# A change to a kernel

A Trainium2 kernel in raw Bass. Each change is traced through the code before it is run; then its result is given, and at the end why.

## The inputs

From the reference program:

~~~python
D_MODEL = 1024
BATCH = 1
SEQ = 256
DEPTH = 2
DEC_BATCH = 8
DEC_SEQ = 8
PAST_LEN = 256
PAGE_SIZE = 128
N_A = (DEPTH + 1) // 2
N_C = DEPTH // 2
D_A = D_MODEL // 2
H_A = 4
DH_A = D_A // H_A
MLSTM_CHUNK = 64
D_B = D_MODEL // 2
CONV_GROUPS = 8
CONV_W = 3
A_SPLITS = (D_A, 2 * D_A, 3 * D_A, 4 * D_A, 4 * D_A + H_A, 4 * D_A + 2 * H_A,
            4 * D_A + 2 * H_A + D_B, 4 * D_A + 2 * H_A + 2 * D_B)
A_COLS = 4 * D_A + 2 * H_A + 3 * D_B
H_C = 8
DH_C = D_MODEL // (2 * H_C)
D_C = 2 * H_C * DH_C
Q_BLOCK = 128
ROPE_THETA = 10000.0
N_MEM = 256
H_M = 4
DH_M = D_MODEL // H_M
N_GROUPS = 4
E_PER_GROUP = 8
TOP_K_IN_GROUP = 2
D_FF_EXPERT = D_MODEL // 4
EPS = 1e-6
kernel_name = "hybrid_mlstm_shortconv_diffattn_hmoe_step"
~~~

The reference program's inputs, by name, type and shape:

~~~text
x_prompt: float32 [1, 256, 1024]
x_sample: float32 [8, 8, 1024]
state_mlstm_C: float32 [1, 8, 4, 128, 128]
state_mlstm_n: float32 [1, 8, 4, 128]
state_mlstm_m: float32 [1, 8, 4]
state_conv: float32 [1, 8, 2, 512]
cache_k: float32 [1, 20, 128, 8, 2, 64]
cache_v: float32 [1, 20, 128, 8, 128]
page_table: int32 [8, 2]
cache_mem_k: float32 [2, 8, 256, 4, 256]
cache_mem_v: float32 [2, 8, 256, 4, 256]
mem_prompt: float32 [1, 256, 1024]
norm_mix_g: float32 [2, 1024]
norm_mem_g: float32 [2, 1024]
norm_ffn_g: float32 [2, 1024]
final_norm_g: float32 [1024]
w_in_a: float32 [1, 1024, 3592]
gate_b_a: float32 [1, 2, 4]
head_norm_g_a: float32 [1, 512]
conv_w_b: float32 [1, 3, 512]
w_out_a: float32 [1, 1024, 1024]
w_qkv_c: float32 [1, 1024, 3072]
lambda_c: float32 [1, 4, 64]
subln_g_c: float32 [1, 128]
w_out_c: float32 [1, 1024, 1024]
w_mem_q: float32 [2, 1024, 1024]
w_mem_k: float32 [2, 1024, 1024]
w_mem_v: float32 [2, 1024, 1024]
w_mem_o: float32 [2, 1024, 1024]
w_router_g: float32 [2, 1024, 4]
b_router_g: float32 [2, 4]
w_router_e: float32 [2, 1024, 32]
b_router_e: float32 [2, 32]
w_exp_gate: float32 [2, 4, 8, 1024, 256]
w_exp_up: float32 [2, 4, 8, 1024, 256]
w_exp_down: float32 [2, 4, 8, 256, 1024]
~~~

## The kernel

This version passes the check below. Parts that the changes do not touch are left out, as marked.

~~~python
import math
import numpy as np
D = 1024
KD = D // 128
NP, NB, NI = 256, 8, 8
NS = NB * NI
T = NP + NS
HA, HC, HM = 4, 8, 4
PAST, PAGE = 256, 128
NG, EPG = 4, 8
NE = NG * EPG
EPS = 1e-6
WSCALE = 64.0
# ... lines 14 to 17 left out
NPAIR = NE // 2
ROUNDS = T // CAP
TILES = ((0, 128), (128, 128), (256, 64))
CONST = {}
_at = 0
for _n, _w in (("ident", 128), ("rot", 128), ("fold_pair", 64), ("fold_heads", 64), ("cos", T), ("sin", T),
               ("rank_g", 4), ("rank_e", 8), ("map_pair", 1), ("map_heads", 1), ("map_slot", 1)):
# ... lines 25 to 27 left out
MASK = {}
_at = 0
for _n, _w in (("m_tri", 128), ("m_samp", 64), ("m_pair", 64), ("m_new", 512), ("seg", T), ("segneg", T)):
# ... lines 31 to 38 left out
        at, w = CONST[name] if name in CONST else MASK[name]
# ... lines 40 to 80 left out
UNIT = {}
_at = 0
for _n, _w in STREAM:
# ... lines 84 to 89 stand in the diff
    c[:, NSLOT:] = np.arange(128)[:, None] < np.arange(128)[None]
    return c
def build(nc, a, o):
# ... lines 93 to 95 left out
    F32, F16, BF16, I32 = mybir.dt.float32, mybir.dt.float16, mybir.dt.bfloat16, mybir.dt.int32
    ALU, ACT, AX = mybir.AluOpType, mybir.ActivationFunctionType, mybir.AxisListType
    ds = bass.ds
    ctx = ExitStack()
    ctx.enter_context(nc.allow_non_contiguous_dma("small vectors and strided outputs"))
    def sb(name, shape, dt=F32):
        return ctx.enter_context(nc.sbuf_tensor(name, shape, dt))
    def sem(name):
# ... lines 104 to 107 left out
    ones = sb("ones", [128, 128])
    epsc = sb("epsc", [128, 2])
    vecs = sb("vecs", [NVEC, 128])
# ... lines 111 to 119 stand in the diff
    mkv = sb("mkv", [128, 2, 4096])
    memkT = mkv[:, :, 0:2048].rearrange("p l (k n) -> p l k n", k=KD)
    memv = mkv[:, :, 2048:4096].rearrange("p l (t n) -> p l t n", t=2)
    rstd = sb("rstd", [128, 2, T])
    brt = sb("brt", [128, 2, 36])
# ... lines 125 to 128 left out
    wrt = sb("wrt", [128, 2, KD, 36])
    roff = sb("roff", [1, ROUNDS * NE + 1], I32)
    ptab = sb("ptab", [1, 16], I32)
    NAR = (nc.sbuf_bytes_remaining - 1024) // 4
    arena = sb("arena", [128, NAR])
    ps = ctx.enter_context(nc.psum_tensor("ps", [128, 8, 512], F32))
    def const(name, rows=128):
        at, w = CONST[name]
# ... lines 137 to 139 left out
        at, w = MASK[name]
        return maskb[0:rows, at:at + w]
    def area(start, base=None):
        base = arena if base is None else base
# ... lines 144 to 165 left out
    ah, al = take(KD, T, dt=F16), take(KD, T, dt=F16)
# ... lines 167 to 207 left out
    zc = take(24, T)
# ... lines 209 to 231 left out
    lg = take(3, 36)
# ... lines 233 to 251 left out
    iota, before = rc[:, 0:NSLOT], rc[:, NSLOT:NSLOT + 128]
    xg = bx[:].rearrange("p (k c) -> p k c", k=9)
    zs = bx[:, 0:2560].rearrange("p (b c) -> p b c", b=5)
    xnh, xnl = (x.rearrange("p s n -> p (s n)")[:, 0:27 * 128].rearrange("p (i k c) -> p i k c", i=3, k=9)
                for x in (wh, wl))
# ... lines 257 to 260 left out
    sq = take(KD, T)
    names = """const_in tab_in vec_in small_in x_in gate_in cst_ready vec_ps vec_ev tr_ps tr_ev w_hi w_lo w_used
# ... lines 263 to 269 stand in the diff
        zs_act zs_dve zt_ps kt_act kt_dve bs_ps bo_ps bo_ev qp_ready padded id_in mem_hi""".split()
    S = {n: sem(n) for n in names}
    ML = [{n: sem(f"moe{l}_{n}") for n in """xe_ready up_ps sel_ps sel_ready tanh_ready h_ready ht_ps ht_ready y_ps
           y_hi y_lo chain""".split()} for l in range(2)]
    mem_in = [sem("mem_in0"), sem("mem_in1")]
    gu_in = [sem("gu_in0"), sem("gu_in1")]
    dw_in = [sem("dw_in0"), sem("dw_in1")]
    gu_used = sem("gu_used")
    dw_used = sem("dw_used")
    w_load = [sem(f"w_load{n}") for n in range(4)]
    slot_in = [sem("slot_in0"), sem("slot_in1")]
    k_in = [sem("k_in0"), sem("k_in1")]
    v_in = [sem("v_in0"), sem("v_in1"), sem("v_in2")]
    K_IN, V_IN = {}, {}
    for _k, _n in (("m0", 16), ("d", 32), ("m1", 16)):
        for _b in range(NB):
            K_IN[_k, _b] = _n + max([v for (k, b), v in K_IN.items() if b % 2 == _b % 2], default=0)
            V_IN[_k, _b] = _n + max([v for (k, b), v in V_IN.items() if b % 3 == _b % 3], default=0)
    c_out = [sem("c_out0"), sem("c_out1")]
    class Chain:
        def __init__(self, eng, name, loop):
            self.eng, self.sem, self.n = eng, name, 0
            self.lsem, self.base, self.per, self.i, self.k = loop, 0, 0, None, 0
        def __call__(self, ins):
            if self.i is None:
                self.n += 1
                ins.then_inc(self.sem, 1)
                self.eng.wait_ge(self.sem, self.n)
            else:
                self.k += 1
                ins.then_inc(self.lsem, 1)
                self.eng.wait_ge(self.lsem, self.i * self.per + (self.base + self.k))
        def enter(self, i, per):
            self.i, self.per, self.k = i, per, 0
        def leave(self, rounds):
            assert self.k == self.per, (self.k, self.per)
            self.base += rounds * self.per
            self.i = None
    block = ctx.enter_context(nc.Block())
    def cols(w, j0, n=256):
        return w.rearrange("(k p) n -> p k n", p=128)[:, :, ds(j0, n)]
    a_cols = a["w_in_a"][0]
    MATRIX = {"memk0": lambda j: cols(a["w_mem_k"][0], j * 256), "memv0": lambda j: cols(a["w_mem_v"][0], j * 256),
# ... lines 313 to 321 left out
    NPOOL = a["cache_k"].shape[1]
# ... lines 323 to 328 stand in the diff
            kk = dst.shape[1] // 2
            for h in range(2):
                if not first:
                    sp.wait_ge(S["w_lo"], u * 2 + (h - 3))
                sp.dma_start(dst[:, kk * h:kk * h + kk], src[:, kk * h:kk * h + kk]).then_inc(w_load[2 * s + h], 16)
# ... lines 334 to 374 left out
        for name, n in STREAM:
# ... lines 376 to 411 left out
            if name in ("memo0", "memo1"):
                l = int(name[-1])
                sp.wait_ge(S["bpv_ev"], B0[kind] + NB)
                sp.wait_ge(S["ppv_ev"], 4 + 12 * l)
# ... lines 416 to 420 left out
                for p in range(2, NPAIR):
                    if p + 1 < NPAIR:
# ... lines 423 to 473 stand in the diff
            for s in range(2):
                act.wait_ge(S["w_used"], i * 2 + (u0 + s + 1))
# ... lines 476 to 520 stand in the diff
        for i, src in enumerate(srcs):
            m = src.shape[-1]
            last = nc.tensor.transpose(ps[0:m, 4 + g % 4, 128 * i:128 * i + n], src, ident[0:n, 0:n])
        last.then_inc(S["tr_ps"], 1)
    def tr_dve(dve, g, dst, m, n, cnt=4):
        dve.wait_ge(S["tr_ps"], g + 1)
        src = ps[0:m, 4 + g % 4, :].rearrange("p (a b) -> p a b", a=4)[:, 0:cnt, 0:n]
        nc.vector.tensor_copy(dst, src).then_inc(S["tr_ev"], 1)
# ... lines 529 to 552 stand in the diff
            last = nc.vector.scalar_tensor_tensor(xn[:, k, :], xT[:, k, :], vec[:, v:v + 1], rstd[:, 1, :], ALU.mult,
# ... lines 554 to 560 stand in the diff
    def mlstm_pool(pool, link):
# ... lines 562 to 568 left out
    def mlstm_pool_out(pool, link):
# ... lines 570 to 575 left out
        for h in range(HA):
            pool.wait_ge(S["c_ready"], h + 1)
            pool.dma_start(o["s_C"][0, :, h].rearrange("b v k -> v b k"), c0[:, h % 2]).then_inc(c_out[h % 2], 16)
            pool.dma_start(o["p_C"][0, 0, h], cp_out[:, h, :]).then_inc(S["out_c"], 16)
            if h + 2 < HA:
                pool.wait_ge(c_out[h % 2], 16)
                pool.dma_start(c0[:, h % 2], a["state_mlstm_C"][0, :, h + 2].rearrange("b v k -> v b k")
                               ).then_inc(slot_in[h % 2], 16)
        pool.wait_ge(S["n_ready"], 1)
# ... lines 585 to 598 stand in the diff
# ... lines 599 to 603 left out
        for src in (zk, zv):
# ... lines 605 to 609 left out
        for i, (t0, n) in enumerate(TILES):
# ... lines 611 to 709 left out
        nc.scalar.activation(hstd, hstd, ACT.Exp, scale=-0.5).then_inc(S["hstd_ready"], 1)
# ... lines 711 to 731 left out
        for i, (t0, n) in enumerate(TILES):
            tr_dve(dve, G_ML + i, ktok[0:n, i, :].rearrange("p (a b) -> p a b", a=4), n, 128)
        for i, (t0, n) in enumerate(TILES):
# ... lines 735 to 840 left out
        b0, u0, C, nh, nq = c["batch0"], c["unit0"], c["c"], c["nh"], c["nq"]
# ... lines 842 to 966 left out
        b0, u0, nh, nq = c["batch0"], c["unit0"], c["nh"], c["nq"]
# ... lines 968 to 1005 left out
        V = nc.vector
        b0, u0, C, nh, nq, W = c["batch0"], c["unit0"], c["c"], c["nh"], c["nq"], c["width"]
# ... lines 1008 to 1013 left out
            V.tensor_scalar(bst[:, 0:1], bst[:, 2:3], -c["scale"], None, ALU.mult).then_inc(S["bmax_ready"], 1)
# ... lines 1015 to 1056 left out
            V.tensor_scalar(pst[:, 0, 0:nh], pst[:, 2, 0:nh], -c["scale"], None, ALU.mult
                            ).then_inc(S["pmax_ready"], 1)
# ... lines 1059 to 1102 left out
        for src in (8, 16):
# ... lines 1104 to 1134 left out
        for dst in (ktok3, vtok3):
# ... lines 1136 to 1152 left out
        for half in range(2):
# ... lines 1154 to 1160 left out
        for half in range(2):
# ... lines 1162 to 1166 left out
    NFIT = ROUNDS * NE
# ... lines 1168 to 1178 stand in the diff
            for j in range(4):
                last = nc.tensor.transpose(ps[0:n, XBANK[g], 128 * j:128 * j + 128], xn[:, 4 * half + j, t0:t0 + n],
# ... lines 1181 to 1184 left out
        for i, (t0, n) in enumerate(TILES):
# ... lines 1186 to 1190 left out
        for i, (t0, n) in enumerate(TILES):
# ... lines 1192 to 1194 left out
        for i, (t0, n) in enumerate(TILES):
            last = nc.tensor.transpose(ps[0:NE, UB, t0:t0 + n], posw[0:n, i, :], ident[0:n, 0:n])
        last.then_inc(S["pt_ps"], 1)
    def nat_part(g, x):
        i, half = g // 2, g % 2
        n = TILES[i][1]
        return (x[0:n, i, 0:KD, 64 * half:64 * half + 64],
                ps[0:n, XBANK[g], :].rearrange("p (c k) -> p k c", k=KD))
    def route_act(act, l):
        act.wait_ge(S["cleared"], 3 * l + 2)
# ... lines 1205 to 1211 stand in the diff
        nc.scalar.activation(rt[:, 15, :, 0:1], rt[:, 14, :, 0:1], ACT.Exp).then_inc(S["rexp_ready"], 1)
    def route_dve(dve, link, l):
        V = nc.vector
        def bc(x, w):
# ... lines 1216 to 1224 stand in the diff
            link(V.tensor_tensor(rt[:, at + 1, :, 0:w], x, bc(rt[:, at, :, 0:1], w), ALU.is_equal))
# ... lines 1226 to 1243 left out
                        ).then_inc(S["rexp_ready"], 1)
# ... lines 1245 to 1251 stand in the diff
        link(V.tensor_scalar(rt[:, 13, :, 1:2], rt[:, 15, :, 0:1], 1.0, 2.0, ALU.add, ALU.mult))
        link(V.tensor_tensor(rt[:, 13, :, 2:3], rt[:, 13, :, 0:1], rt[:, 13, :, 1:2], ALU.mult))
        link(V.reciprocal(rt[:, 13, :, 3:4], rt[:, 13, :, 2:3]))
        ew, both = rt[:, 20], rt[:, 21]
# ... lines 1256 to 1259 left out
        for dst, src in ((gate, ew), (amat, both)):
# ... lines 1261 to 1284 left out
        for oh, at in ((oh1, 5), (oh2, 6)):
# ... lines 1286 to 1293 left out
        M = ML[l]
# ... lines 1295 to 1312 left out
        M = ML[l]
# ... lines 1314 to 1418 left out
    def moe_act(act, l, rounds):
        M = ML[l]
        last_step = NPAIR * rounds - 1
        for half in range(2):
# ... lines 1423 to 1433 left out
        for q in range(last_step + 1):
            if q or rounds > 1:
                act.wait_ge(M["up_ps"], q + 1)
                nc.scalar.activation(th, ps[:, UB, 0:256], ACT.Tanh, scale=0.5).then_inc(M["tanh_ready"], 1)
            if q:
                y_high(q - 1, 0)
            act.wait_ge(M["ht_ps"], q + 1)
# ... lines 1441 to 1446 stand in the diff
        M = ML[l]
        link = Chain(dve, M["chain"], None)
        V = nc.vector
        last_step = NPAIR * rounds - 1
        for half in range(2):
            for k in range(1, 9, 2) if half == 0 else range(0, 9, 2):
# ... lines 1453 to 1461 left out
        for q in range(last_step + 1):
# ... lines 1463 to 1474 left out
            V.scalar_tensor_tensor(hg, ps[:, UB, 256:512], gcol, ab, ALU.mult, ALU.mult).then_inc(M["h_ready"], 1)
# ... lines 1476 to 1481 stand in the diff
        M = ML[l]
        for q in range(NPAIR * rounds):
# ... lines 1484 to 1491 left out
            for j in range(2):
                at = offset(pool, NE * (q % rounds) + 2 * (q // rounds) + j)
                nc.gpsimd.tensor_copy(xe[:, q % 2, j], xg[:, :, ds(at, CAP)]).then_inc(M["xe_ready"], 1)
    def moe(eng, l, body, *args):
        eng.wait_ge(S["off_ready"], l + 1)
        fits = eng.value_load(roff[0:1, NFIT:NFIT + 1], min_val=0, max_val=1)
        with eng.If(fits > 0):
            body(eng, l, 1, *args)
# ... lines 1500 to 1642 stand in the diff
                tr_dve(dve, g, x_nat[0:n, i, 512 * half:512 * half + 512].rearrange("p (a b) -> p a b", a=4), n, 128)
                g += 1
    def pool_rest(pool, link):
# ... lines 1646 to 1656 stand in the diff
# ... lines 1657 to 1662 left out
                       ).then_inc(S["out_p"], 16)
# ... lines 1664 to 1671 stand in the diff
# ... lines 1672 to 1675 left out
    def _(pool):
        link = None
# ... lines 1678 to 1683 stand in the diff
# ... lines 1684 to 1729 left out
    def _(pe):
        pe.wait_ge(S["id_in"], 16)
        g = G_MEM
        for i in range(2):
            pe.wait_ge(mem_in[i], 16)
            for half in range(2):
# ... lines 1736 to 1742 stand in the diff
# ... lines 1743 to 1748 left out
        for l in range(2):
# ... lines 1750 to 1756 stand in the diff
                    norm_pe(pe, 0)
                pe.wait_ge(S["w_ev"], sum(UNIT[name]))
                if l == 0 and kv == 1:
                    pe.wait_ge(S["std_ready"], 1)
                src = memkT[:, l] if kv == 0 else mvT
                for i in range(2):
                    for half in range(2):
# ... lines 1764 to 1770 stand in the diff
        link = Chain(act, S["act_chain"], None)
        act.dma_start(cst[:, 0:128], a["consts"][:, 0:128]).then_inc(S["id_in"], 16)
        for i in range(2):
            act.dma_start(mem_nat[:, i, :], a["mem_prompt"][0, 128 * i:128 * i + 128, :]).then_inc(mem_in[i], 16)
# ... lines 1775 to 1792 left out
        gemm_copy_act(act, "in_b", z[:, 16:28])
# ... lines 1794 to 1804 stand in the diff
            dve.wait_ge(S["mem_hi"], g + 1)
            nc.vector.tensor_tensor(xl[at], ps[:, 4 + g % 4, :].rearrange("p (a b) -> p a b", a=4), xh[at],
                                    ALU.subtract).then_inc(S["tr_ev"], 1)
# ... lines 1808 to 1815 left out
        for i, (t0, n) in enumerate(TILES):
# ... lines 1817 to 1821 left out
        for l in range(2):
            for kv in range(2):
# ... lines 1824 to 1827 left out
                for i in range(2):
                    for half in range(2):
                        dst = mk_out if kv == 0 else memv[:, l]
                        tr_dve(dve, g, dst[:, i, 512 * half:512 * half + 512].rearrange("p (a b) -> p a b", a=4),
# ... lines 1832 to 1845 stand in the diff
# ... lines 1846 to 1867 left out
~~~

## The check

Each version is built for the chip and then run in the instruction-level simulator with its race detector on. The run must end, and the outputs must be finite and agree with the reference within bounds. A version can fail by a data race, a semaphore race, a deadlock, NaN or inf, wrong values, a read of memory that it has not written, or a refusal by the build. The simulator fills memory that was never written with NaN and refuses most reads of bytes that still belong to an earlier tile.

## Change 1, to the kernel above

~~~diff
--- before.py
+++ after.py
@@ -84,6 +84,14 @@
     UNIT[_n] = (_at, _w)
     _at += _w
 NUNITS = _at
+IN = {}
+_at = 0
+for _n, _w in (("in_a", 2), ("out_a", 2), ("memq0", 4), ("memo0", 2), ("qkv", 4), ("out_c", 2), ("memq1", 4),
+               ("memo1", 2)):
+    IN[_n] = (_at, _w)
+    _at += _w
+SQ = {0: 0, 1: 1, 2: 5, 3: 9, 4: 11, 5: 15, 6: 19}
+XN = {0: 0, 2: 2, 5: 6, 6: 10}
 def slot_constants():
     c = np.zeros((128, NSLOT + 128), np.float32)
     c[:, :NSLOT] = np.arange(NSLOT)
@@ -111,9 +119,11 @@
     vec = sb("vec", [128, NVEC])
     xT = sb("xT", [128, KD, T])
     bx = sb("bx", [128, 9 * NSLOT])
+    rtok = sb("rtok", [128, 2, 3])
     xn = bx[:, 0:KD * T].rearrange("p (k t) -> p k t", k=KD)
     xh, xl = (bx[:, c:c + KD * T // 2].bitcast(F16).rearrange("p (k t) -> p k t", k=KD)
               for c in (KD * T, KD * T * 3 // 2))
+    bh, bl = (bx[:, c:c + KD * T // 2].bitcast(F16).rearrange("p (k t) -> p k t", k=KD) for c in (0, KD * T // 2))
     stg = sb("stg", [128, 2, 2048])
     wh = sb("wh", [128, 2, 2048], F16)
     wl = sb("wl", [128, 2, 2048], F16)
@@ -263,7 +273,7 @@
         w_ev in_hi in_lo sq_ready sum_ready std_ready xn_ready gate_ps gneg_ready gln_ready rows_ready
         kscaled bc_ps d_ready ei_ready s_ps s_ready ct_ps ct_ev q_ready vw_ready num_ps h_ready cn_ps
         c_ready n_ready hsq_ready hsum_ready hstd_ready osig_ready y_ready u_ready dve_chain act_chain
-        dve_loop rot_ps rot_cos rot_done psc_ps pmax_ready pexp_ready pfr_ready pat_ps pat_ev ppv_ps ppv_ev
+        acc_ready rot_ps rot_cos rot_done psc_ps pmax_ready pexp_ready pfr_ready pat_ps pat_ev ppv_ps ppv_ev
         kt_ps bq_ready bmax_ready bexp_ready bfr_ready bat_ps bat_ev bpv_ps bpv_ev lg_ps gexp_ready
         gsel_ready rexp_ready gate_ready rank_ps off_ready rc_in moe_done out_mem out_p out_c out_y ml_ps
         ml_ev cleared xt_ps xt_hi xt_lo posw_ready pt_ps pt_ev pk_ready gate_lo xg_ps xg_act xg_dve z_ps
@@ -323,6 +333,8 @@
     B0 = {"m0": 0, "d": NB, "m1": 2 * NB}
     def stage8(s):
         return stg[:, s].rearrange("p (k n) -> p k n", k=KD)
+    def early8(s):
+        return arena[:, 2048 * s:2048 * s + 2048].rearrange("p (k n) -> p k n", k=KD)
     @block.sync
     def _(sp):
         def load(u, s, dst, src, first=False):
@@ -423,51 +435,87 @@
                         load_up(l, p + 1)
                     load_down(l, p)
                 if l == 0:
+                    sp.wait_ge(gu_used, NPAIR - 1)
+                    for s in range(2):
+                        load(UNIT["qkv"][0] + s, s, early8(s), MATRIX["qkv"](s))
                     sp.wait_ge(dw_used, NPAIR)
-                    for s in range(2):
-                        load(UNIT["qkv"][0] + s, s, stage8(s), MATRIX["qkv"](s))
-    def split_hi(act, u, s):
+    def split_hi(act, u, s, src=None):
+        src = stg[:, s] if src is None else src
         for h in range(2):
             c = slice(1024 * h, 1024 * h + 1024)
             act.wait_ge(w_load[2 * s + h], (u - s) * 8 + 16)
-            nc.scalar.mul(wh[:, s, c], stg[:, s, c], WSCALE).then_inc(S["w_hi"], 1)
-    def split_lo(dve, u, s):
+            nc.scalar.mul(wh[:, s, c], src[:, c], WSCALE).then_inc(S["w_hi"], 1)
+    def split_lo(dve, u, s, src=None):
+        src = stg[:, s] if src is None else src
         for h in range(2):
             c = slice(1024 * h, 1024 * h + 1024)
             dve.wait_ge(S["w_hi"], u * 2 + (h + 1))
-            nc.vector.scalar_tensor_tensor(wl[:, s, c], stg[:, s, c], WSCALE, wh[:, s, c], ALU.mult,
+            nc.vector.scalar_tensor_tensor(wl[:, s, c], src[:, c], WSCALE, wh[:, s, c], ALU.mult,
                                            ALU.subtract).then_inc(S["w_lo"], 1)
     def mm3(out, s, kk, c0_, hi, lo, start, stop, width=256):
         at = kk * width + c0_
         nc.tensor.matmul(out, wh[:, s, at:at + 128], hi, start=start, stop=False)
         nc.tensor.matmul(out, wh[:, s, at:at + 128], lo, start=False, stop=False)
         return nc.tensor.matmul(out, wl[:, s, at:at + 128], hi, start=False, stop=stop)
-    def gemm_pe(pe, name, g, n=T, src=None):
+    def unit_mm(s, n, hi, lo, ks=range(KD)):
+        for j in range(2):
+            for k in ks:
+                last = mm3(ps[:, 2 * s + j, 0:n], s, k, 128 * j, hi[:, k, 0:n], lo[:, k, 0:n], k == 0, k == KD - 1)
+        return last
+    def gemm_pe(pe, name, n=T, src=None, first=0):
         u0, units = UNIT[name]
         hi, lo = (xh, xl) if src is None else src
-        if g is not None:
-            pe.wait_ge(S["in_lo"], 2 * g + 2)
         def unit(u, s):
             pe.wait_ge(S["w_lo"], u * 2 + 2)
             pe.wait_ge(S["w_ev"], u - 1)
-            for j in range(2):
-                for k in range(KD):
-                    last = mm3(ps[:, 2 * s + j, 0:n], s, k, 128 * j, hi[:, k, 0:n], lo[:, k, 0:n], k == 0,
-                               k == KD - 1)
-            last.then_inc(S["w_used"], 1)
-        start = 0
+            unit_mm(s, n, hi, lo).then_inc(S["w_used"], 1)
+        start = first // 2
         if u0 == 0:
             for s in range(2):
                 pe.wait_ge(S["w_lo"], 2 * s + 2)
-                for j in range(2):
-                    for k in range(KD):
-                        last = mm3(ps[:, 2 * s + j, 0:n], s, k, 128 * j, hi[:, k, 0:n], lo[:, k, 0:n], k == 0,
-                                   k == KD - 1)
-                last.then_inc(S["w_used"], 1)
+                unit_mm(s, n, hi, lo).then_inc(S["w_used"], 1)
             start = 1
+        if first % 2:
+            unit(u0 + first, first % 2)
+            start += 1
         with pe.Fori(start, units // 2) as i:
             for s in range(2):
                 unit(i * 2 + (u0 + s), s)
+    def fused_pe(pe, name, n, src):
+        u0, base = UNIT[name][0], IN[name][0]
+        pe.wait_ge(S["w_ev"], u0)
+        for p in range(4):
+            if p % 2 == 0:
+                pe.wait_ge(S["w_lo"], u0 * 2 + p // 2 + 1)
+            pe.wait_ge(S["in_lo"], base + p + 1)
+            last = unit_mm(0, T, *src, ks=(2 * p, 2 * p + 1))
+        last.then_inc(S["w_used"], 1)
+        sum_pe(pe, n)
+        gemm_pe(pe, name, src=src, first=1)
+    def memo_pe(pe, l):
+        u0, n = UNIT[f"memo{l}"][0], 2 + 3 * l
+        def logits(p):
+            pe.wait_ge(S["xn_ready"], XN[n] + p + 1)
+            for k in (2 * p, 2 * p + 1):
+                for i, (t0, w) in enumerate(TILES):
+                    last = nc.tensor.matmul(ps[0:w, 5, 36 * i:36 * i + 36], xn[:, k, t0:t0 + w], wrt[:, l, k, :],
+                                            start=(k == 0 and i == 0), stop=(k == KD - 1), skip_group_check=True)
+            return last
+        pe.wait_ge(S["in_lo"], sum(IN[f"memo{l}"]))
+        for i in range(4):
+            pe.wait_ge(S["w_lo"], (u0 + i) * 2 + 2)
+            pe.wait_ge(S["w_ev"], u0 + i - 1)
+            unit_mm(i % 2, T, xh, xl).then_inc(S["w_used"], 1)
+            if i:
+                logits(i - 1)
+        pe.wait_ge(S["sq_ready"], SQ[n] + 4)
+        pe.wait_ge(S["acc_ready"], 2 * n)
+        for i, (t0, w) in enumerate(TILES):
+            for c in (0, 1, 6, 7):
+                last = nc.tensor.matmul(ps[0:w, 5, 108 + i:109 + i], sq[:, c, t0:t0 + w], ones[:, 0:1], start=False,
+                                        stop=(c == 7), skip_group_check=True)
+        last.then_inc(S["sum_ready"], 1)
+        logits(3).then_inc(S["lg_ps"], 1)
     def gemm_copy_act(act, name, dst, n=T):
         u0, units = UNIT[name]
         with act.Fori(0, units // 2) as i:
@@ -476,45 +524,101 @@
                 nc.scalar.mul(dst[:, ds(i * 4 + 2 * s, 2), :], ps[:, 2 * s:2 * s + 2, 0:n],
                               1 / WSCALE).then_inc(S["w_ev"], 1)
                 split_hi(act, i * 2 + (u0 + s + 2), s)
-    def gemm_split_act(act, name, ahead=True):
+    def gemm_split_act(act, name, norm):
         u0, units = UNIT[name]
-        with act.Fori(0, units // 2 - (not ahead)) as i:
+        for s in range(2):
+            act.wait_ge(S["w_used"], u0 + s + 1)
+            split_hi(act, u0 + s + 2, s)
+            if s == 0:
+                norm_root_act(act, norm)
+        with act.Fori(1, units // 2) as i:
             for s in range(2):
                 act.wait_ge(S["w_used"], i * 2 + (u0 + s + 1))
                 split_hi(act, i * 2 + (u0 + s + 2), s)
+    def gemm_res_act(act, name, n, ahead=True):
+        u0, units = UNIT[name]
+        for i in range(units):
+            u, s, k = u0 + i, i % 2, slice(2 * i, 2 * i + 2)
+            more = ahead or i + 2 < units
+            if more and i + 1 < units:
+                act.wait_ge(S["w_used"], u + 1)
+                split_hi(act, u + 2, s)
+            act.wait_ge(S["w_ev"], u + 1)
+            if n in NFUSED:
+                for c in (2 * i, 2 * i + 1):
+                    v = NVROW[n] + c
+                    last = nc.scalar.mul(bh[:, c, :], xT[:, c, :], vec[:, v:v + 1])
+                last.then_inc(S["in_hi"], 1)
+            if more and i + 1 == units:
+                split_hi(act, u + 2, s)
+            if n == 1 and i == 2:
+                act.wait_ge(S["out_c"], 16 * 10)
+                act.wait_ge(c_out[0], 32)
+                act.wait_ge(c_out[1], 32)
+            nc.scalar.activation(sq[:, k], xT[:, k], ACT.Square).then_inc(S["sq_ready"], 1)
+    def gemm_res_dve(dve, name, n, to=None, ahead=True):
+        u0, units = UNIT[name]
+        for i in range(units):
+            u, s, k = u0 + i, i % 2, slice(2 * i, 2 * i + 2)
+            more = ahead or i + 2 < units
+            dve.wait_ge(S["w_used"], u + 1)
+            nc.vector.scalar_tensor_tensor(xT[:, k, :], ps[:, 2 * s:2 * s + 2, 0:T], 1 / WSCALE, xT[:, k, :],
+                                           ALU.mult, ALU.add).then_inc(S["w_ev"], 1)
+            if more and i + 1 < units:
+                split_lo(dve, u + 2, s)
+            if n in NFUSED:
+                dve.wait_ge(S["in_hi"], IN[to][0] + i + 1)
+                for c in (2 * i, 2 * i + 1):
+                    v = NVROW[n] + c
+                    last = nc.vector.scalar_tensor_tensor(bl[:, c, :], xT[:, c, :], vec[:, v:v + 1], bh[:, c, :],
+                                                          ALU.mult, ALU.subtract)
+                last.then_inc(S["in_lo"], 1)
+            else:
+                dve.wait_ge(S["w_ev"], u + 1)
+                for c in (2 * i, 2 * i + 1):
+                    v = NVROW[n] + c
+                    last = nc.vector.tensor_scalar(xn[:, c, :], xT[:, c, :], vec[:, v:v + 1], None, ALU.mult)
+                last.then_inc(S["xn_ready"], 1)
+            if more and i + 1 == units:
+                split_lo(dve, u + 2, s)
+    def gemm_scale_dve(dve, name, n, dst):
+        u0, units = UNIT[name]
+        r = rstd[:, 1, :].unsqueeze(1).to_broadcast([128, 2, T])
+        def scale(u, s, at):
+            nc.vector.scalar_tensor_tensor(dst[:, at, :], ps[:, 2 * s:2 * s + 2, 0:T], 1 / WSCALE, r, ALU.mult,
+                                           ALU.mult).then_inc(S["w_ev"], 1)
+        for s in range(2):
+            dve.wait_ge(S["w_used"], u0 + s + 1)
+            if s == 0:
+                split_lo(dve, u0 + 2, 0)
+                dve.wait_ge(S["std_ready"], 2 * n + 2)
+            scale(u0 + s, s, slice(2 * s, 2 * s + 2))
+            if s == 1:
+                split_lo(dve, u0 + 3, 1)
+        with dve.Fori(1, units // 2) as i:
+            for s in range(2):
+                dve.wait_ge(S["w_used"], i * 2 + (u0 + s + 1))
+                scale(i * 2 + (u0 + s), s, ds(i * 4 + 2 * s, 2))
+                split_lo(dve, i * 2 + (u0 + s + 2), s)
     def gemm_split_dve(dve, name):
         u0, units = UNIT[name]
         with dve.Fori(0, units // 2) as i:
             for s in range(2):
                 dve.wait_ge(S["w_used"], i * 2 + (u0 + s + 1))
                 split_lo(dve, i * 2 + (u0 + s + 2), s)
-    def gemm_add_dve(dve, name, ahead=True):
-        u0, units = UNIT[name]
-        def add(i, s):
-            dve.wait_ge(S["w_used"], i * 2 + (u0 + s + 1))
-            at = slice(i * 4 + 2 * s, i * 4 + 2 * s + 2) if isinstance(i, int) else ds(i * 4 + 2 * s, 2)
-            nc.vector.scalar_tensor_tensor(xT[:, at, :], ps[:, 2 * s:2 * s + 2, 0:T], 1 / WSCALE, xT[:, at, :],
-                                           ALU.mult, ALU.add).then_inc(S["w_ev"], 1)
-        with dve.Fori(0, units // 2 - (not ahead)) as i:
-            for s in range(2):
-                add(i, s)
-                split_lo(dve, i * 2 + (u0 + s + 2), s)
-        if not ahead:
-            for s in range(2):
-                add(units // 2 - 1, s)
-    def input_act(act, src, n=T, norm=None, dst=None):
+    def input_act(act, src, norm=None, dst=None):
         dst = xh if dst is None else dst
         for half in range(2):
             k = slice(4 * half, 4 * half + 4)
             if norm is not None:
-                act.wait_ge(S["xn_ready"], 2 * norm + half + 1)
-            nc.scalar.copy(dst[:, k, 0:n], src[:, k]).then_inc(S["in_hi"], 1)
-    def input_dve(dve, g, src, n=T, dst=None):
+                act.wait_ge(S["xn_ready"], XN[norm] + half + 1)
+            nc.scalar.copy(dst[:, k], src[:, k]).then_inc(S["in_hi"], 1)
+    def input_dve(dve, name, src, dst=None):
         hi, lo = (xh, xl) if dst is None else dst
         for half in range(2):
             k = slice(4 * half, 4 * half + 4)
-            dve.wait_ge(S["in_hi"], 2 * g + half + 1)
-            nc.vector.tensor_sub(lo[:, k, 0:n], src[:, k], hi[:, k, 0:n]).then_inc(S["in_lo"], 1)
+            dve.wait_ge(S["in_hi"], IN[name][0] + half + 1)
+            nc.vector.tensor_sub(lo[:, k], src[:, k], hi[:, k]).then_inc(S["in_lo"], 1)
     def tr_pe(pe, g, srcs, n):
         if g >= 4:
             pe.wait_ge(S["tr_ev"], g - 3)
@@ -529,24 +633,42 @@
     G_MEM, G_X, G_MKV, G_ML, G_DA, G_Y = 0, 4, 10, 26, 32, 44
     NVROW = {0: VEC["mix"], 1: VEC["mem"], 2: VEC["ffn"], 3: VEC["mix"] + 8, 4: VEC["mem"] + 8, 5: VEC["ffn"] + 8,
              6: VEC["final"]}
-    def norm_act(act, n, ahead=None):
-        nc.scalar.activation(sq[:], xT[:], ACT.Square).then_inc(S["sq_ready"], 1)
-        if ahead is not None:
-            for s in range(2):
-                split_hi(act, UNIT[ahead][0] + s, s)
-        norm_root_act(act, n)
+    NFUSED = (1, 3, 4)
     def norm_root_act(act, n):
         act.wait_ge(S["sum_ready"], n + 1)
         nc.scalar.activation(rstd[:, 0, :], ps[:, 4, 0:T], ACT.Ln, bias=epsc[:, 0:1],
                              scale=1.0 / D).then_inc(S["std_ready"], 1)
         act.wait_ge(S["std_ready"], 2 * n + 1)
         nc.scalar.activation(rstd[:, 1, :], rstd[:, 0, :], ACT.Exp, scale=-0.5).then_inc(S["std_ready"], 1)
+    def norm_tok_act(act, n):
+        act.wait_ge(S["sum_ready"], n + 1)
+        nc.scalar.activation(rtok[0:64, 0, 2:3], ps[0:64, 5, 110:111], ACT.Ln, bias=epsc[0:64, 0:1], scale=1.0 / D)
+        nc.scalar.activation(rtok[:, 0, 0:2], ps[:, 5, 108:110], ACT.Ln, bias=epsc[:, 0:1],
+                             scale=1.0 / D).then_inc(S["std_ready"], 1)
+        act.wait_ge(S["std_ready"], 2 * n + 1)
+        nc.scalar.activation(rtok[:, 1, :], rtok[:, 0, :], ACT.Exp, scale=-0.5).then_inc(S["std_ready"], 1)
+        act.wait_ge(S["std_ready"], 2 * n + 2)
     def norm_pe(pe, n):
-        pe.wait_ge(S["sq_ready"], n + 1)
+        pe.wait_ge(S["sq_ready"], SQ[n] + 1)
         for k in range(KD):
             last = nc.tensor.matmul(ps[:, 4, 0:T], ones[:], sq[:, k, :], start=(k == 0), stop=(k == KD - 1))
         last.then_inc(S["sum_ready"], 1)
-    def norm_dve(dve, link, n):
+    def sum_pe(pe, n):
+        pe.wait_ge(S["sq_ready"], SQ[n + 1])
+        pe.wait_ge(S["acc_ready"], 2 * n)
+        chunks = (0, 1, 4, 5) if n == 3 else (0, 1, 6, 7)
+        for c in chunks:
+            last = nc.tensor.matmul(ps[:, 4, 0:T], ones[:], sq[:, c, :], start=(c == 0), stop=(c == chunks[-1]))
+        last.then_inc(S["sum_ready"], 1)
+    def sum_pool(pool, n):
+        for i in range(2):
+            dst, src = (4 * i, 4 * i + 2) if n == 3 else (0, 2 * i + 2)
+            pool.wait_ge(S["sq_ready"], SQ[n] + i + (1 if n == 3 else 2))
+            if i:
+                pool.wait_ge(S["acc_ready"], 2 * n - 1)
+            nc.gpsimd.tensor_tensor(sq[:, dst:dst + 2], sq[:, dst:dst + 2], sq[:, src:src + 2], ALU.add
+                                    ).then_inc(S["acc_ready"], 1)
+    def norm_dve(dve, n):
         dve.wait_ge(S["std_ready"], 2 * n + 2)
         for k in range(KD):
             v = NVROW[n] + k
@@ -554,7 +676,7 @@
                                                   ALU.mult)
             if k % 4 == 3:
                 last.then_inc(S["xn_ready"], 1)
-        dve.wait_ge(S["xn_ready"], 2 * n + 2)
+        dve.wait_ge(S["xn_ready"], XN[n] + 2)
     SMALL = 16 * 4
     NVIN = 16 * (7 + 2 + 8 + 1)
     DGROUPS = ((0, 128, 0, 256), (1, 128, 256, 128), (2, 64, 384, 64))
@@ -585,14 +707,15 @@
         pool.dma_start(o["s_n"][0].rearrange("b h k -> (b h) k"), nout[0:32, :]).then_inc(S["out_c"], 16)
         pool.dma_start(o["p_n"][0, 0], nout[32:36, :]).then_inc(S["out_c"], 16)
     def mlstm_pe(pe):
-        gemm_pe(pe, "in_a", 0, src=(ah, al))
+        pe.wait_ge(S["in_lo"], 2)
+        gemm_pe(pe, "in_a", src=(ah, al))
         pe.wait_ge(S["gate_in"], 32)
         pe.wait_ge(S["tr_ev"], G_ML)
         for k in range(KD):
             last = nc.tensor.matmul(ps[0:36, 5, 0:T], wgate[:, k, :], xn[:, k, :], start=(k == 0),
                                     stop=(k == KD - 1))
         last.then_inc(S["gate_ps"], 1)
-        gemm_pe(pe, "in_b", 0, src=(ah, al))
+        gemm_pe(pe, "in_b", src=(ah, al))
         pe.wait_ge(S["small_in"], SMALL)
         for c in range(4):
             nc.tensor.transpose(ps[:, 6, 16 * c:16 * c + 16], cnat[0:16, 128 * c:128 * c + 128], ident[0:16, 0:16])
@@ -1168,11 +1291,6 @@
     XBANK = (0, 1, 2, 3, 4, 6)
     UB, Y0, Y1 = 5, 6, 7
     def route_pe(pe, l):
-        for i, (t0, n) in enumerate(TILES):
-            for k in range(KD):
-                last = nc.tensor.matmul(ps[0:n, 5, 36 * i:36 * i + 36], xn[:, k, t0:t0 + n], wrt[:, l, k, :],
-                                        start=(k == 0), stop=(k == KD - 1))
-        last.then_inc(S["lg_ps"], 1)
         for g in range(6):
             i, half = g // 2, g % 2
             t0, n = TILES[i]
@@ -1205,7 +1323,7 @@
         for g in range(6):
             dst, src = nat_part(g, xnh)
             act.wait_ge(S["xt_ps"], 6 * l + g + 1)
-            nc.scalar.copy(dst, src).then_inc(S["xt_hi"], 1)
+            nc.scalar.mul(dst, src, rtok[0:dst.shape[0], 1, g // 2:g // 2 + 1]).then_inc(S["xt_hi"], 1)
         act.wait_ge(S["gsel_ready"], l + 1)
         nc.scalar.activation(rt[:, 4, :, 0:4], rt[:, 3, :, 0:4], ACT.Exp).then_inc(S["gexp_ready"], 1)
         act.wait_ge(S["rexp_ready"], 2 * l + 1)
@@ -1216,9 +1334,11 @@
             return x.to_broadcast([128, 3, w])
         link(V.memset(lg[:, 2, :], 0.0))
         dve.wait_ge(S["lg_ps"], l + 1)
-        V.tensor_tensor(lg[:, 0:2, :], ps[:, 5, 0:72].rearrange("p (t n) -> p t n", t=2),
-                        brt[:, l, :].unsqueeze(1).to_broadcast([128, 2, 36]), ALU.add)
-        link(V.tensor_tensor(lg[0:64, 2, :], ps[0:64, 5, 72:108], brt[0:64, l, :], ALU.add))
+        dve.wait_ge(S["std_ready"], 2 * (2 + 3 * l) + 2)
+        for i, (t0, n) in enumerate(TILES):
+            last = V.scalar_tensor_tensor(lg[0:n, i, :], ps[0:n, 5, 36 * i:36 * i + 36], rtok[0:n, 1, i:i + 1],
+                                          brt[0:n, l, :], ALU.mult, ALU.add)
+        link(last)
         gl, el = lg[:, :, 0:4], lg[:, :, 4:36].rearrange("p t (g e) -> p t g e", g=4)
         def first_max(x, w, rank, at, oh):
             link(V.reduce_max(rt[:, at, :, 0:1], x, AX.X))
@@ -1245,7 +1365,8 @@
         for g in range(6):
             dst, src = nat_part(g, xnl)
             dve.wait_ge(S["xt_hi"], 6 * l + g + 1)
-            V.tensor_tensor(dst, src, nat_part(g, xnh)[0], ALU.subtract).then_inc(S["xt_lo"], 1)
+            V.scalar_tensor_tensor(dst, src, rtok[0:dst.shape[0], 1, g // 2:g // 2 + 1], nat_part(g, xnh)[0],
+                                   ALU.mult, ALU.subtract).then_inc(S["xt_lo"], 1)
         dve.wait_ge(S["gexp_ready"], l + 1)
         link(V.reduce_sum(rt[:, 13, :, 0:1], rt[:, 4, :, 0:4], AX.X))
         dve.wait_ge(S["rexp_ready"], 2 * l + 2)
@@ -1441,6 +1562,9 @@
             nc.scalar.copy(hT[:, q % 2, :], ps[:, UB, 0:256]).then_inc(M["ht_ready"], 1)
             if q:
                 y_high(q - 1, 1)
+        if l == 0:
+            for s in range(2):
+                split_hi(act, UNIT["qkv"][0] + s, s, arena[:, 2048 * s:2048 * s + 2048])
         y_high(last_step, 0)
         y_high(last_step, 1)
     def moe_dve(dve, l, rounds):
@@ -1476,6 +1600,9 @@
             if q:
                 y_low(q - 1, 0)
                 y_low(q - 1, 1)
+        if l == 0:
+            for s in range(2):
+                split_lo(dve, UNIT["qkv"][0] + s, s, arena[:, 2048 * s:2048 * s + 2048])
         y_low(last_step, 0)
         y_low(last_step, 1)
     def moe_pool(pool, l, rounds):
@@ -1500,143 +1627,141 @@
         with eng.Else():
             body(eng, l, ROUNDS, *args)
     ZT = (5, 6, 7, 0, 1)
+    ZO = (0, 2, 4, 1, 3)
+    Z_ACT, Z_DVE = (0, 4, 3), (2, 1)
     def unpack_pe(pe, l):
-        M = ML[l]
-        for i in range(5):
-            if i % 2:
-                pe.wait_ge(S["zs_dve"], 2 * l + i // 2 + 1)
+        for at, i in enumerate(ZO):
+            if i in Z_DVE:
+                pe.wait_ge(S["zs_dve"], 2 * l + Z_DVE.index(i) + 1)
             else:
-                pe.wait_ge(S["zs_act"], 3 * l + i // 2 + 1)
+                pe.wait_ge(S["zs_act"], 3 * l + Z_ACT.index(i) + 1)
             for c in range(4):
-                last = nc.tensor.transpose(ps[:, ZT[i], 128 * c:128 * c + 128], zs[:, i, 128 * c:128 * c + 128],
+                last = nc.tensor.transpose(ps[:, ZT[at], 128 * c:128 * c + 128], zs[:, i, 128 * c:128 * c + 128],
                                            ident)
             last.then_inc(S["zt_ps"], 1)
     def unpack_act(act, l):
-        M = ML[l]
         act.wait_ge(S["z_ps"], l + 1)
-        for i in (0, 2, 4):
+        for i in Z_ACT:
             nc.scalar.copy(zs[:, i, :], ps[:, i, :]).then_inc(S["zs_act"], 1)
     def unpack_dve(dve, l):
-        M = ML[l]
         dve.wait_ge(S["z_ps"], l + 1)
-        for i in (1, 3):
+        for i in Z_DVE:
             nc.vector.tensor_copy(zs[:, i, :], ps[:, i, :]).then_inc(S["zs_dve"], 1)
-        for i in range(5):
-            dve.wait_ge(S["zt_ps"], 5 * l + i + 1)
+        for at, i in enumerate(ZO):
+            dve.wait_ge(S["zt_ps"], 5 * l + at + 1)
             if i < 4:
                 x = xT[:, 4 * (i % 2):4 * (i % 2) + 4, 128 * (i // 2):128 * (i // 2) + 128]
-                z_ = ps[:, ZT[i], :].rearrange("p (c t) -> p c t", c=4)
+                z_ = ps[:, ZT[at], :].rearrange("p (c t) -> p c t", c=4)
                 last = nc.vector.tensor_tensor(x, x, z_, ALU.add)
             else:
                 x = xT[:, :, 256:T].rearrange("p (h c) t -> p h c t", h=2)
-                z_ = ps[:, ZT[i], :].rearrange("p (c h t) -> p h c t", c=4, h=2)
+                z_ = ps[:, ZT[at], :].rearrange("p (c h t) -> p h c t", c=4, h=2)
                 last = nc.vector.tensor_tensor(x, x, z_, ALU.add)
-        last.then_inc(S["moe_done"], 1)
+            if at in (2, 4):
+                last.then_inc(S["moe_done"], 1)
+    def after_moe_act(act):
+        for half in range(2):
+            act.wait_ge(S["moe_done"], half + 1)
+            for k in range(4 * half, 4 * half + 4):
+                v = NVROW[3] + k
+                last = nc.scalar.mul(xh[:, k, :], xT[:, k, :], vec[:, v:v + 1])
+                if k % 2:
+                    last.then_inc(S["in_hi"], 1)
+        for half in range(2):
+            k = slice(4 * half, 4 * half + 4)
+            nc.scalar.activation(sq[:, k], xT[:, k], ACT.Square).then_inc(S["sq_ready"], 1)
+    def after_moe_dve(dve):
+        dve.wait_ge(S["moe_done"], 2)
+        for p in range(4):
+            dve.wait_ge(S["in_hi"], IN["qkv"][0] + p + 1)
+            for k in (2 * p, 2 * p + 1):
+                v = NVROW[3] + k
+                last = nc.vector.scalar_tensor_tensor(xl[:, k, :], xT[:, k, :], vec[:, v:v + 1], xh[:, k, :],
+                                                      ALU.mult, ALU.subtract)
+            last.then_inc(S["in_lo"], 1)
     def clear_pool(pool, l):
-        M = ML[l]
         pool.wait_ge(S["w_used"], sum(UNIT[f"memo{l}"]))
         for x in (xnh, xnl):
             nc.gpsimd.memset(x[:, 0:2, KD, :], 0.0)
             nc.gpsimd.memset(x[:, 2], 0.0).then_inc(S["cleared"], 1)
-        pool.wait_ge(S["xn_ready"], 6 * l + 6)
+        pool.wait_ge(S["std_ready"], 2 * (1 + 3 * l) + 2)
         nc.gpsimd.memset(rstf[:, 0:T], 0.0).then_inc(S["cleared"], 1)
     def pe_memory(pe, l):
-        n = 1 + 3 * l
-        norm_pe(pe, n)
-        gemm_pe(pe, f"memq{l}", (2, 6)[l])
+        fused_pe(pe, f"memq{l}", 1 + 3 * l, (bh, bl))
         pe.wait_ge(S["w_ev"], sum(UNIT[f"memq{l}"]))
         attend_pe(pe, f"m{l}")
         pe.wait_ge(S["bpv_ev"], ATT[f"m{l}"]["batch0"] + 8)
-        gemm_pe(pe, f"memo{l}", (3, 7)[l])
-        norm_pe(pe, n + 1)
-        pe.wait_ge(S["xn_ready"], 2 * n + 4)
+        memo_pe(pe, l)
         route_pe(pe, l)
         moe(pe, l, moe_pe)
         unpack_pe(pe, l)
     def pe_rest(pe):
         pe.wait_ge(S["vec_in"], NVIN)
         pe_memory(pe, 0)
-        norm_pe(pe, 3)
-        gemm_pe(pe, "qkv", 4)
+        fused_pe(pe, "qkv", 3, (xh, xl))
         rope_pe(pe)
         pe.wait_ge(S["tr_ev"], G_Y)
         attend_pe(pe, "d")
         subln_pe(pe)
         pe.wait_ge(S["hstd_ready"], 3)
-        gemm_pe(pe, "out_c", 5)
+        pe.wait_ge(S["in_lo"], sum(IN["out_c"]))
+        gemm_pe(pe, "out_c")
         pe_memory(pe, 1)
         norm_pe(pe, 6)
-        pe.wait_ge(S["xn_ready"], 14)
+        pe.wait_ge(S["xn_ready"], XN[6] + 2)
         g = G_Y
         for i, (t0, n) in enumerate(TILES):
             for half in range(2):
                 tr_pe(pe, g, [xn[:, 4 * half + j, t0:t0 + n] for j in range(4)], 128)
                 g += 1
     def act_memory(act, link, l):
-        n = 1 + 3 * l
-        norm_act(act, n)
-        input_act(act, xn[:], norm=n)
-        gemm_copy_act(act, f"memq{l}", z[:, 0:8])
+        gemm_split_act(act, f"memq{l}", 1 + 3 * l)
         attend_act(act, f"m{l}")
         act.wait_ge(S["bpv_ev"], ATT[f"m{l}"]["batch0"] + 8)
         act.wait_ge(S["ppv_ev"], ATT[f"m{l}"]["unit0"] + 4)
         input_act(act, xn[:])
-        gemm_split_act(act, f"memo{l}", ahead=False)
-        act.wait_ge(S["w_ev"], sum(UNIT[f"memo{l}"]))
-        norm_act(act, n + 1)
+        gemm_res_act(act, f"memo{l}", 2 + 3 * l, ahead=False)
+        norm_tok_act(act, 2 + 3 * l)
         route_act(act, l)
         moe(act, l, moe_act)
         unpack_act(act, l)
     def act_rest(act, link):
-        act.wait_ge(S["w_ev"], sum(UNIT["out_a"]))
-        act.wait_ge(S["out_c"], 16 * 10)
-        act.wait_ge(c_out[0], 32)
-        act.wait_ge(c_out[1], 32)
         act_memory(act, link, 0)
-        act.wait_ge(S["moe_done"], 1)
-        norm_act(act, 3, "qkv")
-        input_act(act, xn[:], norm=3)
-        gemm_copy_act(act, "qkv", zc[:])
+        after_moe_act(act)
+        gemm_split_act(act, "qkv", 3)
         act.wait_ge(S["gneg_ready"], 2)
         nc.scalar.activation(lams[:, 2:4], lams[:, 0:2], ACT.Exp).then_inc(S["gln_ready"], 1)
         attend_act(act, "d")
         subln_act(act, link)
         act.wait_ge(S["y_ready"], 2)
         input_act(act, xn[:])
-        gemm_split_act(act, "out_c")
-        act.wait_ge(S["w_ev"], sum(UNIT["out_c"]))
+        gemm_res_act(act, "out_c", 4)
         act_memory(act, link, 1)
-        act.wait_ge(S["moe_done"], 2)
-        norm_act(act, 6)
+        act.wait_ge(S["moe_done"], 4)
+        nc.scalar.activation(sq[:], xT[:], ACT.Square).then_inc(S["sq_ready"], 1)
+        norm_root_act(act, 6)
     def dve_memory(dve, link, l):
-        n = 1 + 3 * l
-        norm_dve(dve, link, n)
-        input_dve(dve, (2, 6)[l], xn[:])
-        gemm_split_dve(dve, f"memq{l}")
+        gemm_scale_dve(dve, f"memq{l}", 1 + 3 * l, zc[:, 0:8])
         dve.wait_ge(S["w_ev"], sum(UNIT[f"memq{l}"]))
         attend_dve(dve, link, f"m{l}")
         dve.wait_ge(S["ppv_ev"], ATT[f"m{l}"]["unit0"] + 4)
-        input_dve(dve, (3, 7)[l], xn[:])
-        gemm_add_dve(dve, f"memo{l}", ahead=False)
-        norm_dve(dve, link, n + 1)
+        input_dve(dve, f"memo{l}", xn[:])
+        gemm_res_dve(dve, f"memo{l}", 2 + 3 * l, ahead=False)
         route_dve(dve, link, l)
         moe(dve, l, moe_dve)
         unpack_dve(dve, l)
-        dve.wait_ge(S["moe_done"], l + 1)
     def dve_rest(dve, link):
         dve_memory(dve, link, 0)
-        for s in range(2):
-            split_lo(dve, UNIT["qkv"][0] + s, s)
-        norm_dve(dve, link, 3)
-        input_dve(dve, 4, xn[:])
-        gemm_split_dve(dve, "qkv")
+        after_moe_dve(dve)
+        gemm_scale_dve(dve, "qkv", 3, zc[:])
         rope_dve(dve, link)
         attend_dve(dve, link, "d")
         subln_dve(dve, link)
-        input_dve(dve, 5, xn[:])
-        gemm_add_dve(dve, "out_c")
+        input_dve(dve, "out_c", xn[:])
+        gemm_res_dve(dve, "out_c", 4, "memq1")
         dve_memory(dve, link, 1)
-        norm_dve(dve, link, 6)
+        dve.wait_ge(S["moe_done"], 4)
+        norm_dve(dve, 6)
         g = G_Y
         for i, (t0, n) in enumerate(TILES):
             for half in range(2):
@@ -1646,11 +1771,14 @@
         pool.wait_ge(S["out_c"], 16 * 10)
         pool.wait_ge(c_out[0], 32)
         pool.wait_ge(c_out[1], 32)
-        pool.wait_ge(S["in_lo"], 8)
+        sum_pool(pool, 1)
+        pool.wait_ge(S["in_lo"], sum(IN["memo0"]))
         pool.dma_start(rc, a["slots"]).then_inc(S["rc_in"], 16)
+        sum_pool(pool, 2)
         clear_pool(pool, 0)
         moe(pool, 0, moe_pool)
-        pool.wait_ge(S["xn_ready"], 8)
+        pool.wait_ge(S["moe_done"], 2)
+        sum_pool(pool, 3)
         nc.gpsimd.memset(vtok3[:, 2, :], 0.0).then_inc(S["padded"], 1)
         pool.wait_ge(S["w_ev"], UNIT["out_c"][0])
         nc.gpsimd.memset(pb[:, T:384], 0.0).then_inc(S["padded"], 1)
@@ -1664,8 +1792,10 @@
         pool.dma_start(o["s_v"][0].rearrange("b i h d -> (b i) (h d)"), vtok3[0:64, 2, :]).then_inc(S["out_p"], 16)
         nc.gpsimd.memset(zv_dead[:, 0:2048], 0.0)
         nc.gpsimd.memset(qd, 0.0).then_inc(S["padded"], 1)
-        pool.wait_ge(S["in_lo"], 16)
+        sum_pool(pool, 4)
+        pool.wait_ge(S["in_lo"], sum(IN["memo1"]))
         pool.dma_start(rc, a["slots"]).then_inc(S["rc_in"], 16)
+        sum_pool(pool, 5)
         clear_pool(pool, 1)
         moe(pool, 1, moe_pool)
         pool.wait_ge(S["tr_ev"], G_Y + 6)
@@ -1678,6 +1808,7 @@
         nc.gpsimd.memset(ones[:], 1.0)
         nc.gpsimd.memset(wgate[:], 0.0)
         nc.gpsimd.memset(epsc[:, 0:1], EPS)
+        nc.gpsimd.memset(rtok[:], 0.0)
         nc.gpsimd.memset(epsc[:, 1:2], 1.0).then_inc(S["cst_ready"], 1)
         r = 0
         for name in ("norm_mix_g", "norm_mem_g", "norm_ffn_g"):
@@ -1736,7 +1867,7 @@
                 tr_pe(pe, g, [mem_nat[:, i, 512 * half + 128 * j:512 * half + 128 * j + 128] for j in range(4)], 128)
                 g += 1
         pe.wait_ge(S["tr_ev"], G_MEM + 4)
-        gemm_pe(pe, "memk0", None, 256)
+        gemm_pe(pe, "memk0", 256)
         pe.wait_ge(S["x_in"], 32)
         for i, (t0, n) in enumerate(TILES):
             for half in range(2):
@@ -1750,7 +1881,7 @@
             for kv in range(2):
                 name = ("memk", "memv")[kv] + str(l)
                 if l or kv:
-                    gemm_pe(pe, name, None, 256)
+                    gemm_pe(pe, name, 256)
                 if l == 0 and kv == 1:
                     pe.wait_ge(S["tr_ev"], g)
                     pe.wait_ge(S["cst_ready"], 1)
@@ -1764,7 +1895,8 @@
                         tr_pe(pe, g, [src[:, 4 * half + j, 128 * i:128 * i + 128] for j in range(4)], 128)
                         g += 1
         mlstm_pe(pe)
-        gemm_pe(pe, "out_a", 1)
+        pe.wait_ge(S["in_lo"], sum(IN["out_a"]))
+        gemm_pe(pe, "out_a")
         pe_rest(pe)
     @block.scalar
     def _(act):
@@ -1794,11 +1926,11 @@
         mlstm_act(act, link)
         act.wait_ge(S["y_ready"], 1)
         input_act(act, xn[:])
-        gemm_split_act(act, "out_a")
+        gemm_res_act(act, "out_a", 1)
         act_rest(act, link)
     @block.vector
     def _(dve):
-        link = Chain(dve, S["dve_chain"], S["dve_loop"])
+        link = Chain(dve, S["dve_chain"], None)
         for g in range(G_MEM, G_MEM + 4):
             i, half = g // 2, g % 2
             at = (slice(None), slice(4 * half, 4 * half + 4), slice(128 * i, 128 * i + 128))
@@ -1832,14 +1964,14 @@
                                128, 128)
                         g += 1
                 if kv == 1 and l == 0:
-                    norm_dve(dve, link, 0)
+                    norm_dve(dve, 0)
                 if kv == 0 and l == 1:
-                    input_dve(dve, 0, xn[:], dst=(ah, al))
+                    input_dve(dve, "in_a", xn[:], dst=(ah, al))
         gemm_split_dve(dve, "in_a")
         gemm_split_dve(dve, "in_b")
         mlstm_dve(dve, link)
-        input_dve(dve, 1, xn[:])
-        gemm_add_dve(dve, "out_a")
+        input_dve(dve, "out_a", xn[:])
+        gemm_res_dve(dve, "out_a", 1, "memq0")
         dve_rest(dve, link)
 _INS = ['x_prompt', 'x_sample', 'state_mlstm_C', 'state_mlstm_n', 'state_mlstm_m', 'state_conv', 'cache_k', 'cache_v',
         'page_table', 'cache_mem_k', 'cache_mem_v', 'mem_prompt', 'norm_mix_g', 'norm_mem_g', 'norm_ffn_g',
~~~

### Trace

1. Hunks in order.
- Tables `IN`, `SQ`, `XN` replace hand-counted semaphore targets.
- `rtok` [128,2,3] is added, and `bh`, `bl` are F16 views of words 0..2559 of `bx`, over `xn`.
- `dve_loop` is replaced by `acc_ready`. `early8` views arena words 0..4095, and the first two qkv units load there after `gu_used` >= 15.
- Gemm helpers: `split_*` take a source. `unit_mm`, `fused_pe`, `memo_pe` (banks 0-3, bank 5), `gemm_split_act`, `gemm_res_act/dve` and `gemm_scale_dve` are new or rewritten.
- Norms: `norm_tok_act` reads bank 5, `sum_pe` writes bank 4, and `sum_pool` adds within `sq`.
- Routing: logits move out of `route_pe`, and `rtok` scales `xnh`, `xnl` and the logits.
- MoE: qkv splits move before the last `y_high`/`y_low`. The unpack order becomes `ZO`, and `moe_done` gets two increments per layer.
- Callers, pool waits and the `rtok` memset follow.

2. Do the tables match the increments? `in_hi`/`in_lo`: in_a 2, out_a 2 (to 4), memq0 4 (to 8), memo0 2 (to 10), qkv 4 (to 14), out_c 2 (to 16), memq1 4 (to 20), memo1 2 (to 22). The fused producers give one per unit over four units, and `after_moe_act` increments at odd k, four times. `sq_ready`: 1, then 4 to 5, 4 to 9, 2 to 11, 4 to 15, 4 to 19, 1 to 20. `xn_ready`: 2, 6, 10, 12. All agree with `SQ` and `XN`.

3. `sum_pool`, n=1: the wait for `SQ`+2=3 covers chunks 0-3 and adds 2:4 into 0:2. The second trip waits for 4 and for `acc_ready` 1, and adds 4:6. The PE then sums chunks 0,1,6,7 after `acc_ready` 2. For n=3 the squares come in halves; 2:4 goes into 0:2 and 6:8 into 4:6, and chunks (0,1,4,5) are summed. The wait on `2 * n - 1` orders the dependent Pool additions. Values are right.

4. Can `gemm_res_act` and `gemm_res_dve` wait on each other? Trip 0: ACT waits for `w_used`, splits u+2, then waits for `w_ev`. DVE adds (`w_ev`), does `split_lo` against the high split already issued, then waits for `in_hi`. The last trip on both sides puts the split after the input part. At i == 2, n == 1, ACT waits for outputs that Pool issues from earlier mlstm results. No cycle. Chunks 0-3 of `sq` are written before that wait; the aliasing of `sq` with `c0` or `cp_out` is in lines left out.

5. `bh` overlays `xn`. ACT has finished its own `input_act` read, and its first `bh` write waits for `w_ev`, which DVE raises after its `input_dve` reads. `bl` waits for `in_hi`. The PE reads `xh`, `xl` for out_a at words 2560..5119, disjoint. Closed.

6. `fused_pe`, memq0: `pe.wait_ge(S["w_ev"], u0)` frees banks 0-3. p=0,1 need weight half 0 and p=2,3 half 1, matching `p // 2 + 1`. `gemm_pe(first=1)` runs unit u0+1, then Fori from 1. ACT's root waits for `sum_ready`, produced before unit u0+1; DVE's scaling waits for `std_ready`. PE unit u0+1 needs only `w_ev` u0. No deadlock. The destination changes from `z[:, 0:8]` to `zc[:, 0:8]`; whether they share an address is left out.

7. Early qkv loads: with two alternating slots, `gu_used` 15 means pair 14 (slot 0) is done and only pair 15 is active; the arena placement of the slots is left out. `stg` receives the next unit only after `dw_used` 16. The splits overwrite `wh`/`wl`, which hold `xnh`/`xnl`; the PE gather into `xg` precedes the pair loop by the order of the `xg` fill, though those lines are left out. The `w_load` target `(u - s) * 8 + 16` is unchanged and still counts one load per half.

8. Unpack: after `ZO` entries 0,2,4, chunks 0-3 are complete for all tokens, so `moe_done` 1 is right. Bank 0 is rewritten at position 3 after `zs_act` 1; bank 1 at position 4 after `zs_dve` 2. `xh` starts at word 2560, where `zs` ends. Closed.

9. `memo_pe`, bank 5: the first logits matmul (k=0, i=0) starts with 128 rows and clears all four quadrants. Later tiles and columns 108..110 use `start=False` on cleared bits, so they overwrite first and then add. The Trainium skill, on the PSUM page, gives this idiom for disjoint columns. Numbers are right, and `rtok` rows 64..127 of column 2 come from the memset, so Exp reads zeros there.

10. Who touches bank 5 once the token sums finish? The PE issues:
`last.then_inc(S["sum_ready"], 1)`
`logits(3).then_inc(S["lg_ps"], 1)`
ACT in `norm_tok_act` does `act.wait_ge(S["sum_ready"], n + 1)`, then reads `ps[0:64, 5, 110:111]` and `ps[:, 5, 108:110]`. `logits(3)` writes `ps[0:w, 5, 36 * i:36 * i + 36]`, columns 0..107 of bank 5, on partitions 0..127 and 0..63.
Does any wait separate them? `logits(3)` waits only for `xn_ready` at `XN[n] + 4`, which is 6 for n=2. DVE raises that from `gemm_res_dve` after its last add, with no dependence on ACT's Ln. ACT's read does not wait for `lg_ps`. Neither side is ordered with the other.

11. Is the overlap only theoretical? ACT squares the last chunk after the last `w_ev`; DVE writes the last two `xn` chunks after the same `w_ev`. By the time the sums finish, `xn_ready` is probably 6, so six matmuls of `logits(3)` follow immediately while ACT wakes on `sum_ready` and reads. The bytes are disjoint, but the PSUM page of the Trainium skill says two engines on one bank and quadrant collide even at disjoint columns, and that guarding must be by bank × quadrant. In the old form ACT read bank 4 while the logits went to bank 5, so this pair is new.

12. Does DVE join the conflict? `route_dve` waits for `lg_ps` and for `std_ready` 2n+2, so its reads follow both PE and ACT. Only the ACT/PE pair is open. Layer 1 repeats it with n=5.

13. Other new waits: `clear_pool` waits for `std_ready` 4, after the n=1 root, and the n=2 root now writes `rtok`, so the memset of `rstf` has no later norm writer in that layer. The next `sq` writes follow `sum_ready` of the previous norm on ACT. Closed.

14. Weighing: counts, wait cycles and arithmetic hold where printed. The aliasing of `z`/`zc`, `sq` and the arena slots cannot be settled from printed lines. The one fault shown by code is the unordered ACT read and PE write of bank 5 after `sum_ready`, first met in layer 0 at the end of memo0. The forecast is a PSUM bank conflict, reported as a data race. The remaining doubt is whether the detector works by bank or only by bytes.

Verdict before the run: it fails with a data race (chance of passing: 36 in 100).

### Result

The version failed with a data race.

~~~text
PsumBankConflict: PSUM bank conflict (core 0): Activation READ(ps) and the earlier PE WRITE(ps) both use PSUM bank 5, partitions 0-31, and nothing orders them: the earlier instruction is PE instruction #2757 and engine Activation is only synchronized with PE instructions through #2752.
Prior Instruction I-9583 :  PE Matmult out=[dt.float32@ps_set+2596:[[4096, 128], [1, 36]]] in=[dt.float32@wrt_set+252:[[576, 128], [1, 36]], dt.float32@bx_set+2368:[[6336, 128], [1, 128]]] start_tensor_calc=False stop_tensor_calc=True tile_size=(128, 128) tile_position=(0, 0) 
Current Instruction I-22604 : ACT Activation wait:S[sum_ready]>=3 out=[dt.float32@rtok_set+2:[[6, 64], [1, 1]]] in=[dt.float32@ps_set+2670:[[4096, 64], [1, 1]], dt.float32@epsc_set:[[2, 64], [1, 1]], 0.0009765625, 0] func=ActivationFunctionType.Ln 
~~~

## Trying a fix

Step 10 found this. ACT's Ln reads `ps` at 2670, bank 5 column 110, after `sum_ready` >= 3, which covers PE #2752. PE #2757 writes 2596, column 36; `wrt` offset 252 makes it k=7, i=1 of `logits(3)`. Issuing `logits(3)` before the sums puts it under `sum_ready`.

~~~diff
--- before.py
+++ after.py
@@ -509,4 +509,5 @@
             if i:
                 logits(i - 1)
+        logits(3).then_inc(S["lg_ps"], 1)
         pe.wait_ge(S["sq_ready"], SQ[n] + 4)
         pe.wait_ge(S["acc_ready"], 2 * n)
@@ -516,5 +517,4 @@
                                         stop=(c == 7), skip_group_check=True)
         last.then_inc(S["sum_ready"], 1)
-        logits(3).then_inc(S["lg_ps"], 1)
     def gemm_copy_act(act, name, dst, n=T):
         u0, units = UNIT[name]
~~~

All PE writes to bank 5 in `memo_pe` now precede the increment that ACT waits for. DVE still reads after `lg_ps` and `std_ready`, so it follows the sums through ACT. `logits(3)` waits only for `xn_ready`, which DVE raises without needing the sums, so no cycle appears. Semaphore counts and the `start` order stay. The remaining risk is a second fault hidden until now in the arena loads, the `sq` aliases or routing, where lines are left out. Chance of passing: 74 in 100.

The patched version passed the check.

The pass confirms that issuing `logits(3)` before the token sums orders the reported pair in both layers. The cure is real: `sum_ready` now follows all of `memo_pe`'s bank 5 writes. It gives up the overlap of `logits(3)` with ACT's `Ln`, and the sums now also wait for the last `xn_ready`. A wait for `lg_ps` in `norm_tok_act` would be another place. The patched version was not run on a chip.

## Why change 1 failed

The deciding rule, in the message and on the PSUM page of the Trainium skill, is bank × quadrant: two engines may not touch one without order, even at disjoint columns. The old code kept the norm's sum in bank 4 and the logits in bank 5, so ACT's read never met the logits writes.

A chip would be exposed too: the PSUM page measures TensorE-write against ScalarE-read at disjoint columns as `PSUM_COLLISION`, mostly with wrong data read, when the accesses overlap in time.

The trace in hindsight. Steps 10 and 11 decided it. Step 6 is false in "PE unit u0+1 needs only `w_ev` u0": `unit` also waits for `w_lo` at (u0 + 1)*2 + 2. That split is issued at the end of the preceding gemm or MoE, so its finding of no deadlock stands. The result settles the doubt in step 14: the detector works by bank and partitions, not by bytes alone. Steps 4, 6 and 7 left aliasing open on omitted lines, and step 7's ordering of the `xg` gather was a guess; the pass of the patched version shows no checker fault there. Layer 1's repeat in step 12 was not reached in the failing run, and the patched version passed with the new order in both layers.

To carry over. When a reduction is moved into a PSUM bank that a matmul group still fills, check that every write by the other engine to that bank and quadrant is ordered with the read, before it or after it, and not only the writes to the columns it reads.
